# A change to a kernel

A Trainium2 kernel in Tile. Each change is traced through the code before it is run; then its result is given, and at the end why.

## The inputs

From the reference program:

~~~python
D_MODEL = 2048
BATCH = 1
SEQ = 256
DEPTH = 4
N_MIXERS = 4
N_SSD = (DEPTH + 3) // 4
N_FOX = (DEPTH + 2) // 4
N_MLA = (DEPTH + 1) // 4
N_S5 = DEPTH // 4
ALPHA = (2.0 * DEPTH) ** 0.25
BETA = (8.0 * DEPTH) ** -0.25
LN_EPS = 1e-5
RMS_EPS = 1e-6
Q_BLOCK = 128
SSD_EXPAND = 2
SSD_D_INNER = SSD_EXPAND * D_MODEL
SSD_HEADDIM = 64
SSD_HEADS = SSD_D_INNER // SSD_HEADDIM
SSD_GROUPS = 8
SSD_STATE = 128
SSD_CONV = 4
SSD_CHUNK = 128
SSD_CONV_DIM = SSD_D_INNER + 2 * SSD_GROUPS * SSD_STATE
SSD_IN_DIM = SSD_D_INNER + SSD_CONV_DIM + SSD_HEADS
DT_PROJ_SCALE = 0.1
FOX_HEADS = 16
FOX_HEAD_DIM = D_MODEL // FOX_HEADS
FOX_WIDTH = FOX_HEADS * FOX_HEAD_DIM
FOX_IN_DIM = 4 * FOX_WIDTH + FOX_HEADS
FGATE_PROJ_SCALE = 0.1
MLA_HEADS = 16
MLA_Q_RANK = 512
MLA_KV_RANK = 512
MLA_NOPE = 128
MLA_ROPE = 64
MLA_V = 128
MLA_WIDTH = MLA_HEADS * MLA_V
MLA_IN_DIM = MLA_Q_RANK + MLA_KV_RANK + MLA_ROPE + MLA_WIDTH
ROPE_BASE = 10000.0
S5_WIDTH = D_MODEL
S5_GROUP = 16
~~~

The reference program's inputs, by name, type and shape:

~~~text
x: float32 [1, 256, 2048]
positions: int32 [1, 256]
ln_g: float32 [4, 2048]
ln_b: float32 [4, 2048]
ssd_w_in: float32 [1, 2048, 10304]
ssd_conv_w: float32 [1, 4, 6144]
ssd_conv_b: float32 [1, 6144]
ssd_dt_bias: float32 [1, 64]
ssd_a_log: float32 [1, 64]
ssd_d: float32 [1, 64]
ssd_norm_w: float32 [1, 4096]
ssd_w_out: float32 [1, 4096, 2048]
fox_w_in: float32 [1, 2048, 8208]
fox_f_bias: float32 [1, 16]
fox_w_out: float32 [1, 2048, 2048]
mla_w_in: float32 [1, 2048, 3136]
mla_q_norm: float32 [1, 512]
mla_kv_norm: float32 [1, 512]
mla_w_q_up: float32 [1, 512, 3072]
mla_w_kv_up: float32 [1, 512, 4096]
mla_w_out: float32 [1, 2048, 2048]
s5_w_in: float32 [1, 2048, 4096]
s5_lambda_re: float32 [1, 128, 64]
s5_lambda_im: float32 [1, 128, 64]
s5_log_step: float32 [1, 128]
s5_b_re: float32 [1, 128, 64, 16]
s5_b_im: float32 [1, 128, 64, 16]
s5_c_re: float32 [1, 128, 16, 64]
s5_c_im: float32 [1, 128, 16, 64]
s5_d: float32 [1, 2048]
s5_w_glu: float32 [1, 2048, 2048]
s5_b_glu: float32 [1, 2048]
s5_w_out: float32 [1, 2048, 2048]
~~~

## The kernel

This version passes the check below. Parts that the changes do not touch are left out, as marked.

~~~python
import math
from contextlib import ExitStack
import numpy as np
import concourse.bass as bass
import concourse.tile as tile
from concourse import mybir
from concourse.masks import make_identity
F32 = mybir.dt.float32
F32R = mybir.dt.float32r
I32 = mybir.dt.int32
AF = mybir.ActivationFunctionType
ALU = mybir.AluOpType
AX = mybir.AxisListType
PSUM = bass.MemoryType.PSUM
P = 128
T = 256
D = 2048
KB = D // P
# ... lines 19 to 21 left out
BIG = 3.0e38
RSQRT_SEED = float(0x5F3759DF)
class Core:
    def __init__(self, tc, ctx, A):
        self.tc, self.nc, self.A = tc, tc.nc, A
        nc = self.nc
        pool = lambda name, bufs=1, **kw: ctx.enter_context(tc.tile_pool(name=name, bufs=bufs, **kw))
        self.cp = pool("consts")
        self.wp = pool("weights")
        self.hp = pool("hT")
        self.tp = pool("temps", 2)
        self.ps = pool("ps", 4, space=PSUM)
        self.dp = pool("dram", 1, space=bass.MemoryType.DRAM)
# ... lines 35 to 54 stand in the diff
        out = []
        for i in range(2):
            r = self.wp.tile([P, n // 2], F32, tag="raw", bufs=7, name="raw")
            nc.sync.dma_start(r, src[:, i * (n // 2):(i + 1) * (n // 2)])
# ... lines 59 to 65 stand in the diff
        mm = self.nc.tensor.matmul
        mm(ps, s[0], m[0], start=first, stop=False)
        mm(ps, s[0], m[1], start=False, stop=False)
        mm(ps, s[1], m[0], start=False, stop=last)
    def acc(self, name="acc"):
# ... lines 71 to 81 stand in the diff
        for q, src in enumerate(srcs):
            halves = self.block(src, 4 * n)
            steps = [(i, j, t) for i in range(2) for j in range(2) for t in range(2)]
            if tail and q == len(srcs) - 1:
                steps.sort(key=lambda s: s[2])
            for i, j, t in steps:
                kb = 4 * q + 2 * i + j
                a = [x[kb0 + kb][:, t * P:(t + 1) * P] for x in aT]
# ... lines 90 to 96 stand in the diff
        for q, src in enumerate(srcs):
# ... lines 98 to 104 stand in the diff
                        end = kb == 4 * n - 1 and c % 2 == 1
# ... lines 106 to 111 stand in the diff
        seed = self.tp.tile([P, n], I32, tag=tag + "s", name="seed")
        nc.vector.tensor_scalar(seed, v.bitcast(I32), -0.5, RSQRT_SEED, op0=ALU.mult, op1=ALU.add)
        cur = seed.bitcast(F32)
# ... lines 115 to 127 left out
        nc.scalar.activation(e, a, AF.Exp, scale=-1.0)
# ... lines 129 to 142 left out
    def new_yT(self, pool, n=KB):
        yh = [pool.tile([P, T], F32R, name=f"yh{k}") for k in range(n)]
        yl = [pool.tile([P, T], F32R, name=f"yl{k}") for k in range(n)]
        return yh, yl
    def first_hT(self):
        nc, A = self.nc, self.A
        hT = self.new_hT()
        for q in range(4):
            raw = self.wp.tile([P, 4, T], F32, tag="raw", bufs=7, name="xraw")
# ... lines 152 to 156 left out
    def split(self, hi, lo, f):
        self.nc.scalar.copy(hi, f)
        self.nc.vector.tensor_tensor(lo, f, hi, op=ALU.subtract)
    def out_layer(self, li, parts, out=None):
        nc = self.nc
        hres = self.hres
        st = self.tp.tile([P, 2, 4, 6], F32, tag="bnst", name="bnst")
        for cb in range(4):
            ps = parts(cb)
# ... lines 166 to 180 left out
        hT = None if out is not None else self.new_hT()
        for c in range(4):
            cs = slice(c * 512, (c + 1) * 512)
# ... lines 184 to 186 left out
            if hT is not None:
                for half in range(2):
# ... lines 189 to 193 left out
                    for j in range(2):
                        kb = c * 4 + half * 2 + j
                        src = pt[:, j * T:(j + 1) * T]
                        g, b = self.gT[:, li, kb:kb + 1], self.bT[:, li, kb:kb + 1]
                        nc.scalar.activation(hT[0][kb], src, AF.Identity, bias=b, scale=g)
                        f = self.tp.tile([P, T], F32, tag="hf", name="hf")
                        nc.vector.tensor_scalar(f, src, g, b, op0=ALU.mult, op1=ALU.add)
# ... lines 201 to 211 stand in the diff
                eng.tensor_tensor(x, x, gb[0], op=ALU.mult)
                eng.tensor_tensor(x, x, gb[1], op=ALU.add)
                if out is not None:
                    nc.sync.dma_start(out[t * P:(t + 1) * P, cs], x)
        return hT
    def attend(self, lg, V, h, shift=None):
# ... lines 218 to 244 left out
def ssd(C, hT, out):
    nc, A = C.nc, C.A
    mm, tr = nc.tensor.matmul, nc.tensor.transpose
    G, E, NH = 8, 8, 64
    with C.tc.tile_pool(name="ssd", bufs=1) as sp, C.tc.tile_pool(name="ssd_t", bufs=1) as tp:
        arena = C.cp.tile([P, 4096], F32, tag="hres", name="arena")
        small = {}
        for k, shape in (("cw", [P, 48, 4]), ("cb", [P, 48]), ("nw", [P, 32]), ("dtb", [NH, 1]), ("alog", [NH, 1])):
# ... lines 253 to 273 left out
        def conv(src, ti, pool_tag, bufs):
            ps = C.acc("cps")
# ... lines 276 to 284 left out
        def decays():
# ... lines 286 to 295 left out
            for c in range(2):
                cs = slice(c * P, (c + 1) * P)
# ... lines 298 to 304 left out
        for g in range(G):
            zs = arena[:, 2048 + (g % 2) * 1024:2048 + (g % 2 + 1) * 1024].rearrange("p (t f) -> p t f", t=2)
            for t, ps in enumerate(C.proj_tok([A["ssd_z"][g, q] for q in range(4)], hT)):
                nc.scalar.activation(zs[:, t], ps, AF.Tanh, scale=0.5)
                nc.vector.scalar_tensor_tensor(zs[:, t], zs[:, t], 1.0, ps, op0=ALU.add, op1=ALU.mult)
# ... lines 310 to 316 stand in the diff
                nc.gpsimd.partition_broadcast(arena[:, r * 512:(r + 1) * 512], rows[32 * r:32 * r + 1])
            for c in range(2):
                for e in range(E):
# ... lines 320 to 325 left out
            for c in range(2):
                cs = slice(c * P, (c + 1) * P)
# ... lines 328 to 338 left out
            xs = tp.tile([P, 2, 512], F32, tag="xs", name="xs")
# ... lines 340 to 348 left out
            st = tp.tile([P, 512], F32, tag="st", name="st")
# ... lines 350 to 368 left out
            for half in range(2):
                pt = C.aux("ypt")
                for j in range(2):
                    for c in range(2):
                        k0 = (2 * half + j) * P
                        tr(pt[:, j * T + c * P:j * T + (c + 1) * P], xs[:, c, k0:k0 + P], C.ident)
                for j in range(2):
                    kb = 4 * g + 2 * half + j
# ... lines 377 to 389 stand in the diff
            for t in range(2):
                nc.scalar.copy(V[cb][:, t], ps[t])
        v_strip(0)
        fb = fp.tile([H, 1], F32, name="fb")
# ... lines 394 to 413 left out
        for h in range(H):
# ... lines 415 to 421 left out
            for nm in ("fox_q", "fox_k"):
                ps = C.acc(nm)
# ... lines 424 to 428 left out
            zps = C.acc("zps")
            C.proj_T(A["fox_z"][h], hT, zps[:, 0:T])
            th = tp.tile([P, T], F32, tag="th", name="th")
            nc.scalar.activation(th, zps[:, 0:T], AF.Tanh, scale=0.5)
            nc.vector.scalar_tensor_tensor(th, th, 1.0, zps[:, 0:T], op0=ALU.add, op1=ALU.mult)
            ck = tp.tile([P, 2, P], F32, tag="ck", name="ck")
            row = tp.tile([1, T], F32, tag="row", name="row")
# ... lines 436 to 442 stand in the diff
            mm(lps[:, 128:256], q[:, 128:256], k[:, 128:256], start=True, stop=True)
            mm(lps[:, 256:384], q[:, 128:256], k[:, 0:128], start=True, stop=True)
            lg = tp.tile([P, 384], F32, tag="lg", name="lg")
            sc = P ** -0.5
# ... lines 447 to 449 left out
            y = tp.tile([P, T], F32, tag="yf", name="yf")
# ... lines 451 to 466 left out
def mla(C, hT, out):
    nc, A = C.nc, C.A
    H, R, NR = 16, 64, 512
# ... lines 470 to 475 stand in the diff
        nc.gpsimd.dma_start(frq, A["inv_freq"])
        qn = mp.tile([P, 2, 4], F32, name="qn")
        nc.gpsimd.dma_start(qn, A["mla_nT"])
        pos = mp.tile([P, 2], F32, name="pos")
# ... lines 480 to 507 left out
        c0 = 0
        for si, n in enumerate(LAT_STRIPS):
            ps = C.proj_tok([A[f"mla_lat{si}"][q] for q in range(4)], hT, n=n)
# ... lines 511 to 549 left out
        zs = [mp.tile([P, T], F32, name=f"zs{h}") for h in range(H)]
        for h in range(H):
            zps = C.acc("zps")
            C.proj_T(A["mla_z"][h], hT, zps[:, 0:T])
            th = tp.tile([P, T], F32, tag="th", name="th")
# ... lines 555 to 557 left out
        for s in range(2):
            ps = C.proj_tok([A["mla_qr"][s, 0]], latT[0])
# ... lines 560 to 567 left out
        sc = (P + R) ** -0.5
        for g in range(4):
            qs, ks = [], []
# ... lines 571 to 578 left out
            for c in range(4):
# ... lines 580 to 583 left out
                lps = C.aux("lps")
                for d, qt, kt in ((0, 0, 0), (1, 1, 1), (2, 1, 0)):
                    o, a, e = lps[:, d * P:(d + 1) * P], slice(qt * P, (qt + 1) * P), slice(kt * P, (kt + 1) * P)
# ... lines 587 to 593 stand in the diff
                nc.vector.scalar_tensor_tensor(y, o[:, 0:T], 0.5, zs[h], op0=ALU.mult, op1=ALU.mult)
                C.split(yT[0][h], yT[1][h], y)
        return C.out_layer(2, lambda cb: C.proj_tok([A["mla_o"][cb, q] for q in range(4)], yT, tail=cb == 3), out)
LN2_HI = 0.693359375
LN2_LO = math.log(2.0) - LN2_HI
def s5_params(C, sp):
    nc, A = C.nc, C.A
# ... lines 601 to 612 stand in the diff
    s2k, ki = ki, ki.bitcast(I32)
    def expm1(x):
        V.tensor_scalar(x, x, -88.1, 88.8, op0=ALU.max, op1=ALU.min)
        V.tensor_scalar(k, x, 1.0 / math.log(2.0), ROUND, op0=M, op1=Ad)
        V.tensor_scalar(k, k, ROUND, None, op0=Sb)
# ... lines 618 to 625 left out
    V.scalar_tensor_tensor(step, pm, 1.0, s2k, op0=Ad, op1=M)
    V.tensor_tensor(ar, lre, step, op=M)
    V.tensor_tensor(ai, lim, step, op=M)
    expm1(ar)
    V.tensor_tensor(e1, pm, s2k, op=M)
    V.tensor_tensor(er, e1, s2k, op=Ad)
    V.scalar_tensor_tensor(e1, s2k, -1.0, e1, op0=Ad, op1=Ad)
    reduce_angle(nc, r, k, ai)
    h, h2 = ar, ai
    V.tensor_scalar(h, r, 0.5, None, op0=M)
    V.tensor_tensor(h2, h, h, op=M)
# ... lines 637 to 639 left out
    V.scalar_tensor_tensor(sn, sn, 1.0, h, op0=Ad, op1=M)
    V.tensor_scalar(cs, h2, -1.0 / math.factorial(14), None, op0=M)
    for n in (12, 10, 8, 6, 4, 2):
        V.scalar_tensor_tensor(cs, cs, (-1.0) ** (n // 2) / math.factorial(n), h2, op0=Ad, op1=M)
    cm = h
# ... lines 645 to 651 stand in the diff
    V.scalar_tensor_tensor(br, cm, 1.0, er, op0=Ad, op1=M)
    V.scalar_tensor_tensor(bi, sn, -1.0, er, op0=M, op1=M)
    V.scalar_tensor_tensor(u, cm, 1.0, e1, op0=Ad, op1=M)
    V.tensor_tensor(u, u, cm, op=Ad)
    V.tensor_tensor(qr, lre, lre, op=M)
    V.tensor_tensor(qi, lim, lim, op=M)
    V.tensor_tensor(qr, qr, qi, op=Ad)
    V.reciprocal(cs, qr)
    w = e1
    V.tensor_tensor(qr, u, lre, op=M)
    V.scalar_tensor_tensor(w, bi, -1.0, lim, op0=M, op1=M)
    V.tensor_tensor(qr, qr, w, op=Ad)
    V.tensor_tensor(qr, qr, cs, op=M)
    V.scalar_tensor_tensor(qi, bi, -1.0, lre, op0=M, op1=M)
# ... lines 666 to 672 stand in the diff
        G.tensor_tensor(pw[:, n, 0], u, w, op=Sb)
# ... lines 674 to 702 stand in the diff
        G.tensor_tensor(t0[:, :, 0], bre, q(qi), op=M)
        G.tensor_tensor(t1[:, :, 0], bim, q(qr), op=M)
        G.tensor_tensor(bb[:, 1], t0[:, :, 0], t1[:, :, 0], op=Ad)
        d = bd[n % 2]
# ... lines 707 to 888 stand in the diff
def body(tc, A, out, layers=(0, 1, 2, 3)):
    nc = tc.nc
    with ExitStack() as ctx:
# ... lines 892 to 901 stand in the diff
    K, Cn = w.shape
    return np.ascontiguousarray(w.reshape(K // P, P, Cn // m, m).transpose(2, 1, 0, 3).reshape(Cn // m, P, K // P * m))
def k_blocks(w, n=512):
    K, Cn = w.shape
    return np.ascontiguousarray(w.reshape(K // 512, 4, P, Cn // n, n).transpose(3, 0, 2, 1, 4).reshape(Cn // n, K // 512, P, 4 * n))
def prep(inp):
# ... lines 908 to 933 left out
    c0 = 0
# ... lines 935 to 950 left out
    u = w[:, :D].reshape(D, 4, 4, P).transpose(0, 2, 1, 3).reshape(D, D)
    o["s5_u"], o["s5_z"] = k_blocks(u), t_blocks(w[:, D:])
    o["s5_glu"], o["s5_o"] = t_blocks(g["s5_w_glu"][0]), k_blocks(g["s5_w_out"][0])
    o["s5_dT"] = np.ascontiguousarray(g["s5_d"][0].reshape(KB, P).T)
# ... lines 955 to 962 stand in the diff
    o["s5_bc"] = np.ascontiguousarray(np.stack(bc).reshape(4, P, 16, 4, 16).transpose(2, 1, 0, 3, 4))
    return o
def kernel(**inputs):
# ... lines 966 to 969 left out
    A = {k[3:]: nc.dram_tensor(k, v.shape, mybir.dt.from_np(v.dtype), kind="ExternalInput").ap() for k, v in arrays.items()}
# ... lines 971 to 975 left out
~~~

## The check

Each version is built for the chip and then run in the instruction-level simulator with its race detector on. The run must end, and the outputs must be finite and agree with the reference within bounds. A version can fail by a data race, a semaphore race, a deadlock, NaN or inf, wrong values, a read of memory that it has not written, or a refusal by the build. The simulator fills memory that was never written with NaN and refuses most reads of bytes that still belong to an earlier tile. Tile gives a tile its slot at its first write; tiles of one tag take their slots in the order in which the code first writes them, while other ready work may be reordered; a deadlock over slots is found when the kernel is built. The race detector takes semaphore waits and drains, with what follows from them, as order. Queue order serves between TensorE's matmuls and transposes, except in the row-tile case below; on another engine it does not order a compute instruction's write after an earlier compute instruction's read, whatever the distance. It also counts as data races, when nothing orders them, two engines on one PSUM bank and 32-partition quadrant, reads included; two matmuls from different row tiles of one tiling mode into one bank and quadrant; and two Pool instructions in which different Q7 cores both read or both write the same 16 partitions, the cores being counted from each operand's start partition. A wait on an engine's compute instruction covers its earlier compute instructions. Most reads of SBUF or PSUM bytes last written under another tensor's name are refused, padding included.

## Change 1, to the kernel above

~~~diff
--- before.py
+++ after.py
@@ -35,20 +35,23 @@
         self.ident = self.cp.tile([P, P], F32, name="ident")
         make_identity(nc, self.ident)
         self.hres = None
+        self.share_lo = False
         self.gT = self.cp.tile([P, 4, KB], F32, name="gT")
         self.bT = self.cp.tile([P, 4, KB], F32, name="bT")
     def load_small(self):
         nc, A = self.nc, self.A
         nc.gpsimd.dma_start(self.gT, A["ln_gT"])
         nc.gpsimd.dma_start(self.bT, A["ln_bT"])
-    def load_res(self):
+    def load_res(self, src):
         self.hres = self.cp.tile([P, 2, D], F32, tag="hres", name="hres")
-        self.nc.gpsimd.dma_start(self.hres, self.A["x"].rearrange("(t p) d -> p t d", p=P))
-    def causal(self, fill, keep_upper, blocks=2):
-        m = self.cp.tile([P, blocks, P], F32, name="mask_up" if keep_upper else "mask_lo")
+        self.nc.gpsimd.dma_start(self.hres, src.rearrange("(t p) d -> p t d", p=P))
+    def store_res(self):
+        self.res_d = self.dp.tile([T, D], F32, name="res_d")
+        self.nc.gpsimd.dma_start(self.res_d.rearrange("(t p) d -> p t d", p=P), self.hres)
+    def causal(self, pool):
+        m = pool.tile([P, 2, P], F32, name="mask")
         self.nc.gpsimd.memset(m, 0.0)
-        cm, st = (-1, 1) if keep_upper else (1, -1)
-        self.nc.gpsimd.affine_select(m, m, [[0, blocks], [st, P]], ALU.is_ge, fill, base=0, channel_multiplier=cm)
+        self.nc.gpsimd.affine_select(m, m, [[0, 2], [-1, P]], ALU.is_ge, BIG, base=0, channel_multiplier=1)
         return m
     def block(self, src, n=2048):
         nc = self.nc
@@ -59,7 +62,7 @@
             hi = self.wp.tile([P, n // 2], F32R, tag="whi", bufs=4, name="whi")
             lo = self.wp.tile([P, n // 2], F32R, tag="wlo", bufs=4, name="wlo")
             nc.scalar.copy(hi, r)
-            nc.vector.tensor_tensor(lo, r, hi, op=ALU.subtract)
+            (nc.gpsimd if self.share_lo and i else nc.vector).tensor_tensor(lo, r, hi, op=ALU.subtract)
             out.append((hi, lo))
         return out
     def mm3(self, ps, s, m, first, last):
@@ -71,11 +74,15 @@
         return self.ps.tile([P, 512], F32, tag="acc", bufs=4, name=name)
     def aux(self, name="aux"):
         return self.ps.tile([P, 512], F32, tag="aux", bufs=4, name=name)
-    def proj_T(self, src, hT, ps, m=P):
+    def proj_T_steps(self, src, hT, ps, m=P):
         for i, w in enumerate(self.block(src, KB * m)):
             for j in range(8):
                 kb = 8 * i + j
                 self.mm3(ps, [x[:, j * m:(j + 1) * m] for x in w], [x[kb] for x in hT], kb == 0, kb == KB - 1)
+                yield
+    def proj_T(self, src, hT, ps, m=P):
+        for _ in self.proj_T_steps(src, hT, ps, m):
+            pass
     def proj_tok(self, srcs, aT, n=512, kb0=0, nkb=None, tail=False):
         ps = [self.acc("pt0"), self.acc("pt1")]
         nkb = nkb or 4 * len(srcs)
@@ -90,7 +97,7 @@
                 w = [x[:, j * n:(j + 1) * n] for x in halves[i]]
                 self.mm3(ps[t][:, :n], a, w, kb == 0, kb == nkb - 1)
         return ps
-    def proj_Tk(self, srcs, aT, kb0=0):
+    def proj_Tk(self, srcs, aT, each=None):
         ps = [self.acc("pk0"), self.acc("pk1")]
         mm = self.nc.tensor.matmul
         n = len(srcs)
@@ -98,7 +105,7 @@
             for i, w in enumerate(self.block(src)):
                 for j in range(2):
                     kb = 4 * q + 2 * i + j
-                    a = [x[kb0 + kb] for x in aT]
+                    a = [x[kb] for x in aT]
                     for c in range(4):
                         o = ps[c // 2][:, (c % 2) * T:(c % 2 + 1) * T]
                         ws = [x[:, j * 512 + c * P:j * 512 + (c + 1) * P] for x in w]
@@ -106,6 +113,8 @@
                         mm(o, ws[0], a[0], start=kb == 0 and c % 2 == 0, stop=False)
                         mm(o, ws[0], a[1], start=False, stop=False)
                         mm(o, ws[1], a[0], start=False, stop=end)
+                if each is not None:
+                    each()
         return [ps[c // 2][:, (c % 2) * T:(c % 2 + 1) * T] for c in range(4)]
     def rsqrt(self, v, n, tag):
         nc = self.nc
@@ -201,11 +210,10 @@
                         nc.vector.tensor_tensor(hT[1][kb], f, hT[0][kb], op=ALU.subtract)
         for c in range(4):
             cs = slice(c * 512, (c + 1) * 512)
-            gb = []
-            for nm_ in ("ln_g", "ln_b"):
-                bc = self.tp.tile([P, 512], F32, tag=nm_, name=nm_, bufs=1)
-                nc.gpsimd.dma_start(bc, self.A[nm_][li:li + 1, cs].to_broadcast([P, 512]))
-                gb.append(bc)
+            bc = self.wp.tile([P, 2, 512], F32, tag="raw", bufs=7, name="gb")
+            gb = [bc[:, 0], bc[:, 1]]
+            for i, nm_ in enumerate(("ln_g", "ln_b")):
+                nc.gpsimd.dma_start(gb[i], self.A[nm_][li:li + 1, cs].to_broadcast([P, 512]))
             for t in range(2):
                 x = hres[:, t, cs]
                 eng = nc.gpsimd if out is None else nc.vector
@@ -310,7 +318,7 @@
             if g == 0:
                 decays()
             seg = arena[:, 0:2048].rearrange("p (e c l) -> p e c l", e=E, c=2)
-            rows = C.tp.tile([P, 512], F32, tag="ln_g", name="rows", bufs=1)
+            rows = tp.tile([P, 512], F32, tag="rows", name="rows", bufs=1)
             for r in range(4):
                 nc.gpsimd.dma_start(rows[32 * r:32 * r + 1], acsT[g * E + 2 * r:g * E + 2 * r + 2, :])
             for r in range(4):
@@ -377,13 +385,14 @@
                     src, w = pt[:, j * T:(j + 1) * T], nw[:, kb:kb + 1]
                     nc.scalar.activation(yT[0][kb], src, AF.Copy, scale=w)
                     nc.vector.scalar_tensor_tensor(yT[1][kb], src, w, yT[0][kb], op0=ALU.mult, op1=ALU.subtract)
-        C.load_res()
+        C.load_res(A["x"])
         return C.out_layer(0, lambda cb: C.proj_tok([A["ssd_o"][cb, q] for q in range(8)], yT, tail=cb == 3), out)
 def fox(C, hT, out):
     nc, A = C.nc, C.A
     H = 16
     with C.tc.tile_pool(name="fox", bufs=1) as fp, C.tc.tile_pool(name="fox_t", bufs=2) as tp, C.tc.tile_pool(name="s5p", bufs=1) as pp:
         C.lt = tp
+        mask = C.causal(fp)
         V = [fp.tile([P, 2, 512], F32, tag=f"V{g}", name=f"V{g}") for g in range(4)]
         def v_strip(cb):
             ps = C.proj_tok([A["fox_v"][cb, q] for q in range(4)], hT)
@@ -436,7 +445,7 @@
             nc.gpsimd.dma_start(row, cum[h:h + 1, :])
             nc.gpsimd.partition_broadcast(ck.rearrange("p a b -> p (a b)"), row)
             ckm = tp.tile([P, 2, P], F32, tag="ckm", name="ckm")
-            nc.gpsimd.tensor_tensor(ckm, ck, C.mask_lo, op=ALU.add)
+            nc.gpsimd.tensor_tensor(ckm, ck, mask, op=ALU.add)
             lps = C.aux("lps")
             mm = nc.tensor.matmul
             mm(lps[:, 0:128], q[:, 0:128], k[:, 0:128], start=True, stop=True)
@@ -470,6 +479,7 @@
     mm = nc.tensor.matmul
     with C.tc.tile_pool(name="mla", bufs=1) as mp, C.tc.tile_pool(name="mla_t", bufs=2) as tp:
         C.lt = tp
+        mask = C.causal(mp)
         pos_i = mp.tile([P, 2], I32, name="pos_i")
         nc.gpsimd.dma_start(pos_i, A["pos"])
         frq = mp.tile([P, 32], F32, name="frq")
@@ -587,7 +597,7 @@
                     mm(o, q[:, a], k[:, e], start=True, stop=False)
                     mm(o, qr[:, a], kr_[:, e], start=False, stop=True)
                 lg = tp.tile([P, 384], F32, tag="lg", name="lg")
-                nc.vector.scalar_tensor_tensor(lg[:, 0:256], lps[:, 0:256], sc, C.mask_lo.rearrange("p a b -> p (a b)"), op0=ALU.mult, op1=ALU.subtract)
+                nc.vector.scalar_tensor_tensor(lg[:, 0:256], lps[:, 0:256], sc, mask.rearrange("p a b -> p (a b)"), op0=ALU.mult, op1=ALU.subtract)
                 nc.vector.tensor_scalar(lg[:, 256:384], lps[:, 256:384], sc, None, op0=ALU.mult)
                 o = C.attend(lg, V, c)
                 y = tp.tile([P, T], F32, tag="yf", name="yf")
@@ -601,12 +611,12 @@
     V, G = nc.vector, nc.gpsimd
     M, Ad, Sb = ALU.mult, ALU.add, ALU.subtract
     NJ = 64
-    C.W_d = C.dp.tile([16, P, 1024], F32, name="W_d")
-    C.P_d = C.dp.tile([16, P, 1024], F32, name="P_d")
-    C.T_d = C.dp.tile([16, 8, 16, 8, P], F32, name="T_d")
-    C.A_d = C.dp.tile([P, 4, NJ], F32, name="A_d")
-    work = sp.tile([P, 16, NJ], F32, tag="wt", name="work")
-    lre, lim, ls, k, r, pm, ki, ar, ai, e1, er, sn, cs, u = (work[:, i] for i in range(14))
+    C.W_d = C.dp.tile([4, 2, P, 2, 512], F32, name="W_d")
+    C.P_d = C.dp.tile([4, 2, 64, 4, 4, 2, 64], F32, name="P_d")
+    C.T_d = C.dp.tile([4, 2, 4, 16, 4, 4, 64], F32, name="T_d")
+    C.A_d = C.dp.tile([P, 4, 2, 2, NJ], F32, name="A_d")
+    work = [sp.tile([P, 8, NJ], F32, tag="st", name="work", bufs=2) for _ in range(2)]
+    lre, lim, ls, k, r, pm, ki, ar, ai, e1, er, sn, cs, u = (work[i // 8][:, i % 8] for i in range(14))
     qr, qi = sp.tile([P, NJ], F32, name="qr"), sp.tile([P, NJ], F32, name="qi")
     for t, n in ((lre, "s5_lre"), (lim, "s5_lim"), (ls, "s5_ls")):
         G.dma_start(t, A[n])
@@ -645,7 +655,7 @@
     V.scalar_tensor_tensor(cm, sn, -2.0, sn, op0=M, op1=M)
     V.scalar_tensor_tensor(sn, cs, 1.0, sn, op0=Ad, op1=M)
     V.tensor_scalar(sn, sn, 2.0, None, op0=M)
-    pw = sp.tile([P, 9, 2, NJ], F32, name="pw")
+    pw = sp.tile([P, 5, 2, NJ], F32, name="pw")
     V.memset(pw[:, 0, 0], 1.0)
     V.memset(pw[:, 0, 1], 0.0)
     br, bi = pw[:, 1, 0], pw[:, 1, 1]
@@ -666,7 +676,7 @@
     V.tensor_tensor(w, u, lim, op=M)
     V.tensor_tensor(qi, qi, w, op=Sb)
     V.tensor_tensor(qi, qi, cs, op=M)
-    for n in range(2, 9):
+    for n in range(2, 5):
         a, b = pw[:, n - 1, 0], pw[:, n - 1, 1]
         G.tensor_tensor(u, a, br, op=M)
         G.tensor_tensor(w, b, bi, op=M)
@@ -674,29 +684,44 @@
         G.tensor_tensor(u, a, bi, op=M)
         G.tensor_tensor(w, b, br, op=M)
         G.tensor_tensor(pw[:, n, 1], u, w, op=Ad)
-    a8 = sp.tile([P, 4, NJ], F32, tag="pn", name="a8")
-    for n in range(2):
-        G.tensor_copy(a8[:, n], pw[:, 8, 0])
-    G.tensor_copy(a8[:, 2], pw[:, 8, 1])
-    G.tensor_scalar(a8[:, 3], pw[:, 8, 1], -1.0, 0.0, op0=M, op1=Ad)
-    nc.sync.dma_start(C.A_d, a8)
-    zero = sp.tile([P, 1024], F32, tag="st", name="zero")
+    for n in range(4):
+        at = sp.tile([P, 2, 2, NJ], F32, tag="pn", name="at", bufs=2)
+        for c in range(2):
+            G.tensor_copy(at[:, 0, c], pw[:, 4, 0] if n == 0 else qa[0])
+        if n == 0:
+            qa, qb = (u, pm), (k, r)
+            G.tensor_copy(qa[0], pw[:, 4, 0])
+            G.tensor_copy(qa[1], pw[:, 4, 1])
+        G.tensor_copy(at[:, 1, 0], qa[1])
+        G.tensor_scalar(at[:, 1, 1], qa[1], -1.0, 0.0, op0=M, op1=Ad)
+        nc.sync.dma_start(C.A_d[:, n], at)
+        if n < 3:
+            G.tensor_tensor(qb[0], qa[0], pw[:, 4, 0], op=M)
+            G.tensor_tensor(w, qa[1], pw[:, 4, 1], op=M)
+            G.tensor_tensor(qb[0], qb[0], w, op=Sb)
+            G.tensor_tensor(qb[1], qa[0], pw[:, 4, 1], op=M)
+            G.tensor_tensor(w, qa[1], pw[:, 4, 0], op=M)
+            G.tensor_tensor(qb[1], qb[1], w, op=Ad)
+            qa, qb = qb, qa
+    zero = sp.tile([P, 512], F32, tag="wt", name="zero", bufs=2)
     G.memset(zero, 0.0)
-    for n in range(16):
-        nc.sync.dma_start(C.T_d[n].rearrange("s i a b -> (s i) (a b)"), zero)
+    for f in range(4):
+        for k in range(2):
+            nc.sync.dma_start(C.T_d[f].rearrange("e s i h b f -> (e s i) (h b f)")[:, k * 512:(k + 1) * 512], zero)
     bd = [sp.tile([P, 4, 2, 32], F32, name=f"bd{n}") for n in range(2)]
     for t in bd:
         G.memset(t, 0.0)
     yield
     for n in range(16):
+        ft, gh = n // 4, n % 4
         js = slice(4 * n, 4 * n + 4)
-        bc = sp.tile([P, 4, 4, 16], F32, tag="bc", name="bc")
+        bc = sp.tile([P, 4, 4, 16], F32, tag="bc", name="bc", bufs=2)
         nc.sync.dma_start(bc, A["s5_bc"][n])
         bre, bim, cre, cim = (bc[:, i] for i in range(4))
         q = lambda x: x[:, js, None].to_broadcast([P, 4, 16])
         bb = sp.tile([P, 2, 4, 16], F32, tag="bb", name="bb")
-        t0 = sp.tile([P, 4, 9, 16], F32, tag="t0", name="t0")
-        t1 = sp.tile([P, 4, 9, 16], F32, tag="t1", name="t1")
+        t0 = sp.tile([P, 4, 5, 16], F32, tag="t0", name="t0")
+        t1 = sp.tile([P, 4, 5, 16], F32, tag="t1", name="t1")
         G.tensor_tensor(t0[:, :, 0], bre, q(qr), op=M)
         G.tensor_tensor(t1[:, :, 0], bim, q(qi), op=M)
         G.tensor_tensor(bb[:, 0], t0[:, :, 0], t1[:, :, 0], op=Sb)
@@ -707,182 +732,233 @@
         for b in range(2):
             rows = slice(64 * b, 64 * b + 64)
             G.tensor_copy(d[rows, :, :, 16 * b:16 * b + 16], bb[rows].rearrange("p c j i -> p j c i"))
-        def outer(dst, re, im, nk, rev, swap):
-            pk = pw[:, 0:8][:, ::-1] if rev else pw
+        def outer(dst, re, im, nk, rev):
+            pk = pw[:, 0:4][:, ::-1] if rev else pw
             L = lambda c: pk[:, :, c, js].rearrange("p k j -> p j k")[:, :, :, None].to_broadcast([P, 4, nk, 16])
             X = lambda x: x[:, :, None, :].to_broadcast([P, 4, nk, 16])
             a, b = t0[:, :, 0:nk], t1[:, :, 0:nk]
             G.tensor_tensor(a, L(0), X(re), op=M)
             G.tensor_tensor(b, L(1), X(im), op=M)
-            G.tensor_tensor(dst[:, :, 0], a, b, op=Ad)
+            G.tensor_tensor(dst[:, 0], a, b, op=Ad)
             a, b = t0[:, :, 0:nk], t1[:, :, 0:nk]
             G.tensor_tensor(a, L(0), X(im), op=M)
             G.tensor_tensor(b, L(1), X(re), op=M)
-            if swap:
-                G.tensor_tensor(dst[:, :, 1], b, a, op=Sb)
+            if rev:
+                G.tensor_tensor(dst[:, 1], a, b, op=Sb)
             else:
-                G.tensor_tensor(dst[:, :, 1], a, b, op=Sb)
-        st = sp.tile([P, 4, 2, 8, 16], F32, tag="st", name="wn")
-        outer(st, bb[:, 0], bb[:, 1], 8, True, False)
-        wt = sp.tile([P, 4, 2, P], F32, tag="wt", name="wt")
-        for jj in range(2):
-            wp = C.aux("wp").rearrange("p (j b c f) -> p j b c f", j=2, b=2, c=2)
-            for j in range(2):
+                G.tensor_tensor(dst[:, 1], b, a, op=Sb)
+        st = sp.tile([P, 2, 4, 4, 16], F32, tag="st", name="wn", bufs=2)
+        outer(st, bb[:, 0], bb[:, 1], 4, True)
+        wp = C.aux("wp").rearrange("p (q b c f) -> p q b c f", q=2, b=2, c=2)
+        for qq in range(2):
+            for c in range(2):
+                nc.tensor.transpose(wp[:, qq, :, c, :], st[:, c, 2 * qq:2 * qq + 2].rearrange("p e s i -> p (e s i)"), C.ident)
+        wt = sp.tile([P, 512], F32, tag="wt", name="wt", bufs=2)
+        nc.scalar.copy(wt, wp.rearrange("p q b c f -> p (q b c f)"))
+        nc.sync.dma_start(C.W_d[ft, gh // 2, :, gh % 2], wt)
+        pn = sp.tile([P, 2, 4, 5, 16], F32, tag="pn", name="pn", bufs=2)
+        outer(pn, cre, cim, 5, False)
+        for c in range(2):
+            for b in range(2):
+                nc.sync.dma_start(C.P_d[ft, c, :, gh, :, b], pn[64 * b:64 * b + 64, c, :, 1:5].rearrange("p j r i -> p j (r i)"))
+        kp = C.aux("kp")
+        for e in range(2):
+            for qq in range(2):
                 for c in range(2):
-                    nc.tensor.transpose(wp[:, j, :, c, :], st[:, 2 * jj + j, c].rearrange("p s i -> p (s i)"), C.ident)
-            nc.scalar.copy(wt[:, 2 * jj:2 * jj + 2].rearrange("p j b f -> p (j b f)"), wp.rearrange("p j b c f -> p (j b c f)"))
-        nc.sync.dma_start(C.W_d[n], wt.rearrange("p j b f -> p (j b f)"))
-        pn = sp.tile([P, 4, 2, 9, 16], F32, tag="pn", name="pn")
-        outer(pn, cre, cim, 9, False, True)
-        nc.sync.dma_start(C.P_d[n].rearrange("p (a f) -> p a f", a=8), pn[:, :, :, 1:9].rearrange("p j c r i -> p (j c) (r i)"))
-        kp = C.aux("kp")
-        for j in range(4):
-            for c in range(2):
-                nc.tensor.matmul(kp[:, j * 32:(j + 1) * 32], pn[:, j, c, 0:8].rearrange("p r i -> p (r i)"), d[:, j, c], start=c == 0, stop=c == 1)
-        ks = sp.tile([P, 2, P], F32, tag="ks", name="ks")
-        V.tensor_copy(ks[:, 0], kp[:, 0:P])
-        nc.tensor.transpose(kp[:, 128:256], ks[:, 0], C.ident)
-        V.tensor_copy(ks[:, 1], kp[:, 128:256])
-        for s in range(8):
-            nc.sync.dma_start(C.T_d[n, s].rearrange("i a f -> a i f")[:, :, s * 16:], ks[:, 1, 0:(8 - s) * 16])
+                    nc.tensor.matmul(kp[64 * e:64 * e + 64, qq * 32:(qq + 1) * 32], pn[:, c, 2 * qq + e, 0:4].rearrange("p r i -> p (r i)"),
+                                     d[:, 2 * qq + e, c], start=c == 0, stop=c == 1)
+        ks = sp.tile([P, 64], F32, tag="ks", name="ks", bufs=2)
+        V.tensor_copy(ks, kp[:, 0:64])
+        nc.tensor.transpose(kp[0:64, 128:256], ks, C.ident)
+        kt = sp.tile([64, 2, 64], F32, tag="kt", name="kt", bufs=2)
+        V.tensor_copy(kt, kp[0:64, 128:256].rearrange("p (e f) -> p e f", e=2))
+        for s in range(4):
+            for e in range(2):
+                nc.sync.dma_start(C.T_d[ft, e, s, :, gh].rearrange("i b f -> b i f")[:, :, s * 16:], kt[:, e, 0:(4 - s) * 16])
         yield
 def s5(C, hT, out):
     nc, A = C.nc, C.A
     mm, tr = nc.tensor.matmul, nc.tensor.transpose
-    L, NC = 8, 32
+    L, NC = 4, 64
     if C.W_d is None:
         with C.tc.tile_pool(name="s5p", bufs=1) as pp:
             for _ in s5_params(C, pp):
                 pass
+    C.store_res()
     with C.tc.tile_pool(name="s5", bufs=1) as sp, C.tc.tile_pool(name="s5_t", bufs=1) as tp:
         dT = sp.tile([P, KB], F32, name="dT")
         bg = sp.tile([P, KB], F32, name="bg")
         nc.gpsimd.dma_start(dT, A["s5_dT"])
         nc.gpsimd.dma_start(bg, A["s5_bgT"])
-        a8 = sp.tile([P, 4, 64], F32, name="a8s")
-        nc.gpsimd.dma_start(a8, C.A_d)
-        X = sp.tile([P, NC + 1, 2, 64], F32, name="X")
-        nc.gpsimd.memset(X[:, 0], 0.0)
+        a4 = sp.tile([P, 4, 2, 2, 4, 16], F32, name="a4s")
+        nc.gpsimd.dma_start(a4.rearrange("p n k c f j -> p (n k c f j)"), C.A_d.rearrange("p n k c j -> p (n k c j)"))
+        X = [C.cp.tile([P, 2, 2, 16, NC], F32, tag="hres", name="X0"), sp.tile([P, 2, 2, 16, NC], F32, name="X1")]
         uX, U = [], []
         def mats(src):
             t = C.wp.tile([P, 1024], F32, tag="raw", bufs=7, name="mats")
             nc.sync.dma_start(t, src)
             return t
-        for ft in range(4):
+        def scan(hf):
+            x = X[hf].rearrange("p c f j (m k) -> p c f j m k", k=4)
+            v = nc.vector
+            def mac(dst, src, n, fs, w):
+                shape = [P, 2, 16 * len(fs)] + ([w] if w else [])
+                f0, f1 = 2 * hf + fs[0], 2 * hf + fs[-1] + 1
+                ar, ai = (a4[:, n, i, :, f0:f1].rearrange("p c f j -> p c (f j)") for i in range(2))
+                if w:
+                    ar, ai = (z[:, :, :, None].to_broadcast(shape) for z in (ar, ai))
+                t = tp.tile([P, 2, 512], F32, tag="sc", name="sc", bufs=2)
+                size = 32 * len(fs) * (w or 1)
+                t0, t1 = ((t[:, i, 0:size].rearrange("p (c j m) -> p c j m", c=2, m=w) if w else
+                           t[:, i, 0:size].rearrange("p (c j) -> p c j", c=2)) for i in range(2))
+                v.tensor_tensor(t0, src, ar, op=ALU.mult)
+                v.tensor_tensor(t1, src[:, ::-1], ai, op=ALU.mult)
+                v.tensor_tensor(t0, t0, t1, op=ALU.add)
+                v.tensor_tensor(dst, dst, t0, op=ALU.add)
+            for k in range(1, 4):
+                for f in range(2):
+                    mac(x[:, :, f, :, :, k], x[:, :, f, :, :, k - 1], 0, (f,), 16)
+                    yield
+            fj = lambda m: x[:, :, :, :, m, 3].rearrange("p c f j -> p c (f j)")
+            for m in range(1, 16):
+                mac(fj(m), fj(m - 1), 3, (0, 1), 0)
+                if m % 2:
+                    yield
+            for k in range(3):
+                for f in range(2):
+                    mac(x[:, :, f, :, 1:, k], x[:, :, f, :, 0:15, 3], k, (f,), 15)
+                    yield
+        def u_strip(ft, each):
             x = sp.tile([P, L, 4, NC], F32, tag=f"ux{ft}", name=f"ux{ft}")
-            for gq, ps in enumerate(C.proj_Tk([A["s5_u"][ft, q] for q in range(4)], hT)):
-                eng = nc.scalar.copy if gq % 2 else nc.vector.tensor_copy
-                eng(x[:, :, gq], ps.rearrange("p (c s) -> p s c", s=L))
-            ut = tp.tile([P, 8, L, 16], F32, tag="ut", name="ut")
-            for hf in range(2):
+            for gq, ps in enumerate(C.proj_Tk([A["s5_u"][ft, q] for q in range(4)], hT, each)):
+                nc.scalar.copy(x[:, :, gq], ps.rearrange("p (c s) -> p s c", s=L))
+            ut = tp.tile([P, 2, 8, L, 16], F32, tag="ut", name="ut")
+            for hq in range(2):
                 tp1 = C.aux("tp1")
-                for s in range(4):
-                    tr(tp1[:, s * P:(s + 1) * P], x[:, 4 * hf + s].rearrange("p a c -> p (a c)"), C.ident)
-                src = tp1.rearrange("p (s g i) -> p s g i", s=4, g=8)
-                dst = ut[:, :, 4 * hf:4 * hf + 4].rearrange("p g s i -> p s g i")
-                (nc.scalar.copy if hf else nc.vector.tensor_copy)(dst, src)
-            un = sp.tile([P, 8, P], F32, tag=f"un{ft}", name=f"un{ft}")
-            for hf in range(2):
+                for s in range(L):
+                    tr(tp1[:, s * P:(s + 1) * P], x[:, s, 2 * hq:2 * hq + 2].rearrange("p a c -> p (a c)"), C.ident)
+                src = tp1.rearrange("p (s g i) -> p s g i", s=L, g=8)
+                nc.vector.tensor_copy(ut[:, hq].rearrange("p g s i -> p s g i"), src)
+            un = sp.tile([P, 4, 4, NC], F32, tag=f"un{ft}", name=f"un{ft}")
+            for hq in range(2):
                 tp2 = C.aux("tp2")
                 for g in range(4):
-                    tr(tp2[:, g * P:(g + 1) * P], ut[:, 4 * hf + g].rearrange("p s i -> p (s i)"), C.ident)
-                (nc.scalar.copy if hf else nc.vector.tensor_copy)(un[:, 4 * hf:4 * hf + 4].rearrange("p g c -> p (g c)"), tp2)
+                    tr(tp2[:, g * P:(g + 1) * P], ut[:, hq, 2 * g:2 * g + 2].rearrange("p e s i -> p (e s i)"), C.ident)
+                nc.scalar.copy(un[:, :, 2 * hq:2 * hq + 2].rearrange("p g a c -> p g (a c)"), tp2.rearrange("p (g c) -> p g c", g=4))
             uX.append(x)
             U.append(un)
-            for hf in range(2):
-                vp = C.aux("vp")
-                for g2 in range(2):
-                    w = mats(C.W_d[4 * ft + 2 * hf + g2]).rearrange("p (g q b c f) -> p g q b c f", g=2, q=2, b=2, c=2)
-                    for g in range(2):
-                        for q in range(2):
-                            for c in range(2):
-                                for b in range(2):
-                                    gi = 2 * g2 + g
-                                    c0 = ((gi * 2 + q) * 2 + c) * NC
-                                    mm(vp[64 * b:64 * b + 64, c0:c0 + NC], w[:, g, q, b, c],
-                                       un[:, 4 * hf + gi, (2 * q + b) * NC:(2 * q + b + 1) * NC], start=True, stop=True)
-                src = vp.rearrange("p (j c k) -> p c j k", j=8, c=2)
-                j0 = (8 * ft + 4 * hf) * 2
-                dst = X[:, 1:, :, j0:j0 + 8].rearrange("p k c j -> p c j k")
-                for c in range(2):
-                    (nc.scalar.copy if c else nc.vector.tensor_copy)(dst[:, c], src[:, c])
-        def scan():
-            ar2, ai2 = a8[:, 0:2], a8[:, 2:4]
-            for c in range(NC - 1):
-                p, n = X[:, c + 1], X[:, c + 2]
-                t = tp.tile([P, 2, 2, 64], F32, tag="sc", name="sc", bufs=2)
-                nc.vector.tensor_tensor(t[:, 0], p, ar2, op=ALU.mult)
-                nc.vector.tensor_tensor(t[:, 1], p[:, ::-1], ai2, op=ALU.mult)
-                nc.vector.tensor_tensor(t[:, 0], t[:, 0], t[:, 1], op=ALU.add)
-                nc.vector.tensor_tensor(n, n, t[:, 0], op=ALU.add)
-        scan()
-        zs = [sp.tile([P, T], F32, name=f"zs{k}") for k in range(KB)]
-        def z_tile(kb):
-            zps = C.acc("zps")
-            C.proj_T(A["s5_z"][kb], hT, zps[:, 0:T])
-            th = tp.tile([P, T], F32, tag="th", name="th", bufs=2)
-            nc.scalar.activation(th, zps[:, 0:T], AF.Tanh, scale=0.5)
-            nc.vector.scalar_tensor_tensor(zs[kb], th, 1.0, zps[:, 0:T], op0=ALU.add, op1=ALU.mult)
-        for kb in range(KB):
-            z_tile(kb)
-        yh, yl = [None] * KB, [None] * KB
-        for ft in range(4):
-            yt = tp.tile([P, L, 8, 16], F32, tag="ut", name="yt")
-            yp = [C.aux("yp0"), C.aux("yp1")]
-            for n2 in range(4):
-                n = 4 * ft + n2
-                tm = mats(C.T_d[n].rearrange("s i a b -> (s i) (a b)")).rearrange("p (g q b f) -> p g q b f", g=2, q=2, b=2)
-                pm = mats(C.P_d[n]).rearrange("p (g q c f) -> p g q c f", g=2, q=2, c=2)
+            for h2 in range(2):
+                w = mats(C.W_d[ft, h2].rearrange("p g f -> p (g f)")).rearrange("p (g q b c f) -> p g q b c f", g=2, q=2, b=2, c=2)
+                vp = [C.aux("vp0"), C.aux("vp1")]
                 for g in range(2):
-                    g8 = 2 * n2 + g
-                    j = (8 * ft + g8) * 2
                     for q in range(2):
-                        o = [yp[b][:, (g8 * 2 + q) * NC:(g8 * 2 + q + 1) * NC] for b in range(2)]
-                        for b in range(2):
-                            mm(o[b], tm[:, g, q, b], U[ft][:, g8, (2 * q + b) * NC:(2 * q + b + 1) * NC], start=True, stop=False)
                         for c in range(2):
                             for b in range(2):
-                                rows = slice(64 * b, 64 * b + 64)
-                                mm(o[b], pm[rows, g, q, c], X[rows, 0:NC, c, j + q], start=False, stop=c == 1)
-            ys = tp.tile([P, 8, 2, 2, NC], F32, tag="ys", name="ys")
-            for b in range(2):
-                src = yp[b].rearrange("p (g q c) -> p (g q) c", g=8, q=2)
-                (nc.scalar.copy if b else nc.vector.tensor_copy)(ys[:, :, :, b].rearrange("p g q c -> p (g q) c"), src)
-            for hf in range(2):
-                yp2 = C.aux("yp2")
+                                for e in range(2):
+                                    rows = slice(64 * e, 64 * e + 64)
+                                    c0 = ((g * 2 + q) * 2 + c) * NC
+                                    mm(vp[e][64 * b:64 * b + 64, c0:c0 + NC], w[rows, g, q, b, c], un[rows, 2 * h2 + g, 2 * q + b],
+                                       start=True, stop=True)
+                for e in range(2):
+                    src = vp[e].rearrange("p (j c k) -> p j c k", j=4, c=2)
+                    dst = X[ft // 2][:, :, ft % 2, 8 * h2 + e:8 * h2 + 8:2].rearrange("p c j k -> p j c k")
+                    (nc.scalar.copy if e else nc.vector.tensor_copy)(dst, src)
+        u_strip(0, None)
+        u_strip(1, None)
+        C.share_lo = True
+        sa, sb = scan(0), scan(1)
+        u_strip(2, lambda: next(sa, None))
+        u_strip(3, lambda: next(sa, None))
+        for _ in sa:
+            pass
+        zs = [sp.tile([P, 4, T], F32, tag=f"zs{k}", name=f"zs{k}") for k in range(4)]
+        zs = [zs[k // 4][:, k % 4] for k in range(KB)]
+        def z_tiles():
+            for kb in range(KB):
+                zps = C.acc("zps")
+                yield from C.proj_T_steps(A["s5_z"][kb], hT, zps[:, 0:T])
+                th = tp.tile([P, T], F32, tag="th", name="th", bufs=3)
+                nc.scalar.activation(th, zps[:, 0:T], AF.Tanh, scale=0.5)
+                nc.vector.scalar_tensor_tensor(zs[kb], th, 1.0, zps[:, 0:T], op0=ALU.add, op1=ALU.mult)
+        yh, yl = [None] * KB, [None] * KB
+        def y_tiles():
+            for ft in range(4):
+                xs = sp.tile([P, 2, 16, NC], F32, tag="xs", name="xs")
+                for b in range(2):
+                    for c in range(2):
+                        nc.sync.dma_start(xs[64 * c:64 * c + 64, b], X[ft // 2][64 * b:64 * b + 64, c, ft % 2])
+                tm = mats(C.T_d[ft].rearrange("e s i h b f -> (e s i) (h b f)")).rearrange("p (g q b f) -> p g q b f", g=4, q=2, b=2)
+                yp = [C.aux("yp0"), C.aux("yp1")]
                 for g in range(4):
-                    tr(yp2[:, g * P:(g + 1) * P], ys[:, 4 * hf + g].rearrange("p q b c -> p (q b c)"), C.ident)
-                src = yp2.rearrange("p (g r i) -> p g r i", g=4, r=L)
-                dst = yt[:, :, 4 * hf:4 * hf + 4].rearrange("p r g i -> p g r i")
-                (nc.scalar.copy if hf else nc.vector.tensor_copy)(dst, src)
-            yf = [tp.tile([P, T], F32, tag=f"yf{gq}", name=f"yf{gq}") for gq in range(4)]
-            for hf in range(2):
-                yp3 = C.aux("yp3")
-                for r in range(4):
-                    tr(yp3[:, r * P:(r + 1) * P], yt[:, 4 * hf + r].rearrange("p g i -> p (g i)"), C.ident)
-                src = yp3.rearrange("p (r a c) -> p a r c", r=4, a=4)
+                    if g % 2 == 0:
+                        pm = mats(C.P_d[ft].rearrange("c p h j b f -> (c p) h (j b f)")[:, g:g + 2]).rearrange(
+                            "p (g q e b f) -> p g q e b f", g=2, q=2, e=2, b=2)
+                    for q in range(2):
+                        for b in range(2):
+                            for e in range(2):
+                                rows = slice(64 * e, 64 * e + 64)
+                                c0 = ((g % 2) * 4 + 2 * q + b) * NC
+                                o = yp[g // 2][rows, c0:c0 + NC]
+                                mm(o, tm[rows, g, q, b], U[ft][rows, g, 2 * q + b], start=True, stop=False)
+                                mm(o[:, 1:], pm[:, g % 2, q, e, b], xs[:, b, 4 * g + 2 * q + e, 0:NC - 1], start=False, stop=True)
+                            yield
+                ys = tp.tile([P, 4, 4, NC], F32, tag="sc", name="ys", bufs=2)
+                for k in range(2):
+                    (nc.scalar.copy if k else nc.vector.tensor_copy)(ys[:, 2 * k:2 * k + 2].rearrange("p g a c -> p (g a c)"), yp[k])
+                yt = tp.tile([P, 2, L, 8, 16], F32, tag="ut", name="yt")
+                for hq in range(2):
+                    yp2 = C.aux("yp2")
+                    for g in range(4):
+                        tr(yp2[:, g * P:(g + 1) * P], ys[:, g, 2 * hq:2 * hq + 2].rearrange("p a c -> p (a c)"), C.ident)
+                    src = yp2.rearrange("p (g r i) -> p g r i", g=8, r=L)
+                    (nc.scalar.copy if hq else nc.vector.tensor_copy)(yt[:, hq].rearrange("p r g i -> p g r i"), src)
+                yf = [tp.tile([P, T], F32, tag=f"yf{gq}", name=f"yf{gq}") for gq in range(4)]
+                for hq in range(2):
+                    yp3 = C.aux("yp3")
+                    for r in range(L):
+                        tr(yp3[:, r * P:(r + 1) * P], yt[:, hq, r].rearrange("p g i -> p (g i)"), C.ident)
+                    src = yp3.rearrange("p (r a c) -> p a r c", r=L, a=2)
+                    for a in range(2):
+                        gq = 2 * hq + a
+                        kb = 4 * gq + ft
+                        dst = yf[gq].rearrange("p (c r) -> p r c", r=L)
+                        nc.vector.scalar_tensor_tensor(dst, uX[ft][:, :, gq], dT[:, kb:kb + 1], src[:, a], op0=ALU.mult, op1=ALU.add)
+                h4 = sp.tile([P, 4, T], F32R, tag=f"ux{ft}", name=f"yh4{ft}")
+                l4 = sp.tile([P, 4, T], F32R, tag=f"un{ft}", name=f"yl4{ft}")
                 for gq in range(4):
                     kb = 4 * gq + ft
-                    dst = yf[gq].rearrange("p (c r) -> p r c", r=L)[:, 4 * hf:4 * hf + 4]
-                    nc.vector.scalar_tensor_tensor(dst, uX[ft][:, 4 * hf:4 * hf + 4, gq], dT[:, kb:kb + 1], src[:, gq], op0=ALU.mult, op1=ALU.add)
-            h4 = sp.tile([P, 4, T], F32R, tag=f"ux{ft}", name=f"yh4{ft}")
-            l4 = sp.tile([P, 4, T], F32R, tag=f"un{ft}", name=f"yl4{ft}")
-            for gq in range(4):
-                kb = 4 * gq + ft
-                yh[kb], yl[kb] = h4[:, gq], l4[:, gq]
-                nc.scalar.activation(yf[gq], yf[gq], AF.Gelu_apprx_tanh)
-                C.split(yh[kb], yl[kb], yf[gq])
+                    yh[kb], yl[kb] = h4[:, gq], l4[:, gq]
+                    nc.scalar.activation(yf[gq], yf[gq], AF.Gelu_apprx_tanh)
+                    C.split(yh[kb], yl[kb], yf[gq])
+                yield
+        zg, yg = z_tiles(), y_tiles()
+        for i in range(4 * 16):
+            next(zg)
+            if i % 5 == 4:
+                next(sb, None)
+        n = 0
+        for i, _ in enumerate(zg):
+            if i % 5 == 4:
+                next(sb, None)
+            while n * 192 < i * 68:
+                next(yg, None)
+                n += 1
+        for _ in yg:
+            pass
+        C.share_lo = False
         y2 = C.new_hT()
+        order = [4 * gq + ft for ft in range(4) for gq in range(4)]
         for kb in range(KB):
             gps = C.acc("gps")
             C.proj_T(A["s5_glu"][kb], (yh, yl), gps[:, 0:T])
-            s = tp.tile([P, T], F32, tag="th", name="sg", bufs=2)
+            s = tp.tile([P, T], F32, tag="th", name="sg", bufs=3)
             nc.scalar.activation(s, gps[:, 0:T], AF.Sigmoid, bias=bg[:, kb:kb + 1])
-            y = tp.tile([P, T], F32, tag="yg", name="yg", bufs=2)
+            y = tp.tile([P, T], F32, tag="th", name="yg", bufs=3)
             nc.vector.tensor_tensor(y, yh[kb], yl[kb], op=ALU.add)
             nc.vector.scalar_tensor_tensor(s, s, 0.5, zs[kb], op0=ALU.mult, op1=ALU.mult)
             nc.vector.tensor_tensor(y, y, s, op=ALU.mult)
             C.split(y2[0][kb], y2[1][kb], y)
+        C.load_res(C.res_d)
         return C.out_layer(3, lambda cb: C.proj_tok([A["s5_o"][cb, q] for q in range(4)], y2, tail=cb == 3), out)
 LAT_STRIPS = (364, 362, 362)
 LAYERS = {0: ssd, 1: fox, 2: mla, 3: s5}
@@ -892,10 +968,9 @@
         C = Core(tc, ctx, A)
         hT = C.first_hT()
         if layers[0] != 0:
-            C.load_res()
+            C.load_res(A["x"])
         C.load_small()
         C.W_d = None
-        C.mask_lo = C.causal(BIG, False)
         for n, li in enumerate(layers):
             hT = LAYERS[li](C, hT, out if n == len(layers) - 1 else None)
 def t_blocks(w, m=P):
@@ -955,8 +1030,8 @@
     o["s5_bgT"] = np.ascontiguousarray(g["s5_b_glu"][0].reshape(KB, P).T)
     def pairs(a):
         r = a.shape[2:]
-        a = a.reshape((2, 2, 32, 64) + r)
-        return np.ascontiguousarray(np.moveaxis(a, (1, 3, 2, 0), (0, 1, 2, 3)).reshape((P, 64) + r))
+        a = a.reshape((2, 2, 16, 2, 64) + r)
+        return np.ascontiguousarray(np.moveaxis(a, (1, 4, 2, 0, 3), (0, 1, 2, 3, 4)).reshape((P, 64) + r))
     o["s5_lre"], o["s5_lim"] = pairs(g["s5_lambda_re"][0]), pairs(g["s5_lambda_im"][0])
     o["s5_ls"] = pairs(np.broadcast_to(g["s5_log_step"][0][:, None], (P, 64)))
     bc = [pairs(g["s5_b_re"][0]), pairs(g["s5_b_im"][0])] + [pairs(g[k][0].transpose(0, 2, 1)) for k in ("s5_c_re", "s5_c_im")]
~~~

### Trace

1. The diff in order.
- `Core`: `share_lo`; `load_res(src)`; `store_res` to DRAM tile `res_d`; `causal(pool)` makes one mask.
- `block`: second `lo` may go to GpSimd. `proj_T` becomes a generator; `proj_Tk` gets `each`.
- `out_layer`: gamma and beta move to one `raw` tile.
- ssd: `rows` moves to its own tag. fox, mla: own `mask`.
- `s5_params`: chunk length 8 becomes 4; DRAM shapes change; `work` shares tag `st`; four powers in `A_d`; new W, P, T layouts.
- `s5`: `X0` in tag `hres`, `X1` new; hierarchical scan; interleaved `z_tiles` and `y_tiles`; `load_res(C.res_d)`.
- `pairs`: new order.

2. Mask. Before, `keep_upper=False` gave `cm, st = (1, -1)` and fill BIG; now `[[0, 2], [-1, P]]`, `channel_multiplier=1`, BIG. The mask is the same. Any call of `causal` in a left-out ssd line cannot be judged.

3. `hres` slot. Does X0 overwrite the residual? `store_res` reads `hres` into `res_d` before X0's first write (in `u_strip(0)`), so X0 must wait for that DMA. X0 is 2*2*16*64 = 4096 floats, the size of `[P, 2, D]`. The last X0 reads are the `xs` DMAs of ft 0 and 1; `load_res(C.res_d)` comes after them in code. The final `out_layer` reads the new `hres`. The release chain has no cycle.

4. `s5_params` tags. `work` holds both `st` slots. The A loop uses u (13), pm (5), k (3), r (4) and w = e1 (9), all before the first `wn`, so both free themselves. `qa` for n=0 is not evaluated before it is set. `at` is 256 floats in a `pn` slot of 640. `A_d[:, n]` holds the power 4(n+1): 4, 8, 12, 16.

5. Signs. `bi` is minus sine, so `pw` holds the conjugate. `outer` for W (`rev`) gives `a - b`, as `swap=False` did; P gives `b - a`, as `swap=True` did. `at[:, 1, 0] = qa[1]` and its negative sit where a8[2] and a8[3] did. Nothing flips.

6. Index order. `pairs`: group = q*64 + b*32 + 2n + e, j = 4n + 2q + e. n = 4*ft + gh, g8 = 2g + e. The W write `[ft, gh // 2, :, gh % 2]` matches the read (g q b c f). `dst` `8*h2+e:8*h2+8:2` gives 8h2 + 4g + 2q + e, as `xs` index `4*g+2*q+e` reads it. T: row qq*32 + 16b + i of `kt` lands at b index 2q + b, which is `tm[rows, g, q, b]`; columns from s*16 take lags 0 to 3-s, and the zero DMAs cover the rest (2 x 512 columns). P stores powers 1 to 4.

7. `mats` of P: the source is `[128, 2, 512]`, the tile `[P, 1024]`. Is the shape refused? The unchanged `dma_start(rows[32 * r:32 * r + 1], acsT[...2 rows])` moves [2, 256] into [1, 512], so equal counts with unequal shapes can build. The T write, [4, 16, F] from [64, F], has the same form.

8. Scan. First: k = 1 to 3 with power 4, w = 16, size 512. Middle: m = 1 to 15, slot 3, power 16, size 64. Last: k = 0, 1, 2 with power 4(k+1) from block m-1, w = 15, size 480. All fit `[P, 2, 512]`. The state before chunk c is needed: `o[:, 1:]` takes `xs[..., 0:NC - 1]`, and chunk 0 has zero state. Every operand has at most three free dims. `sa` gets 16 calls and is then exhausted by `for _ in sa`; `sb` makes 20 yields: 12 calls in the first 64 steps, the rest by about i = 44, while ft 2 begins near n = 34, i = 96. The code thus traces every write of X1 before its read.

9. PSUM row tiles. V: e picks rows 64e and bank `vp[e]`, so two row tiles never share a bank. Y: `o = yp[g // 2][rows, ...]`; row tile 0 writes quadrants 0 and 1, row tile 64 quadrants 2 and 3 of one bank. The Trainium skill puts the hazard at one bank and quadrant, and these differ. The K=128 matmul that follows is of another tiling mode, in TensorE queue order. Each group opens and ends before the next `start` in its quadrants, so the zero region the skill describes clears only finished bits. Column 0 is written by the first matmul alone, hence not stale.
`kp`: e selects column tiles with full K; the transpose overwrites columns 128 to 255 of partitions 0 to 63 after the copy of 0 to 63, and Tile serializes the bank.

10. Slots in the interleave. `tm` lives over 16 y steps, about 45 z steps, or about 6 `raw` tiles plus two `pm`. Do seven slots lock? Slots come from a free pool: `tm` and one `pm` hold two, and five go on circulating, each freed by its split into `hi`/`lo`. aux holds two for `yp` and leaves two for yp2 and yp3. `sc`: one scan temporary at a time plus `ys`. `th`, three slots: s1 takes the third, y1 waits only for iteration 0's end. z steps: 64 + 192 = 256 = 16*16; y yields: 4*17 = 68, and the trailing loop drains the rest.

11. Reuse under new names. `h4` takes `ux{ft}` after the four `scalar_tensor_tensor` reads; `l4` takes `un{ft}` after the matmuls. Both are fully written by `split`, 1024 floats each. `yt` in `ut`, and `ys` in `sc`, are fully written before reading.

12. GpSimd. `lo` from `r` and `hi`: all SBUF, 128 partitions from 0. The A-loop ops are SBUF too. No Pool operand is in PSUM.

13. Space in s5, bytes per partition. consts: 512+256+256+16384 = 17408. weights: 28672+16384+16384 = 61440. hT: 32768 if single-buffered. s5: 128+4096+16384*4+8192 = 77952 (X1, ux, un, zs at 16384 each). s5_t: 8192+4096+3072+4096 = 19456. Temps seen: bnst 384, hf 2048. Sum 211456, against about 208 KiB. The passing code sums to 204800 likewise. About 1,400 bytes remain for temps in left-out lines; those seen (`rsqrt` seeds) are a few bytes wide, so it fits, narrowly. In ssd, fox and mla the removed 4096 for ln_g/ln_b and 1024 for the mask exceed `rows` (2048) or the mask added back.

14. Weighing. No printed line yields an unordered access, a cycle or a wrong index. The riskiest new access is two row tiles in one `yp` bank, closed by `o = yp[g // 2][rows, c0:c0 + NC]`, which keeps them in different quadrants. The residual risk is the thin space margin of step 13. The expectation is that the version will pass.

Verdict before the run: it passes the check (chance of passing: 77 in 100).

### Result

The version passed the check.

## Why change 1 passed

A near version was refused by the build:

~~~text
ValueError: Not enough space for pool "s5_t" with 20 kb per partition, max_allocated=0 in MemoryType.SB. There was 18.40625 kb per partition left
  Pool allocated at kernel.py:787
  line 1048, in kernel: body(tc, A, out)
  line 966, in body: with ExitStack() as ctx:
~~~

From that version to this one (the hunks that bear on the fault; 4 others are left out):

~~~diff
--- before.py
+++ after.py
@@ -49,9 +49,8 @@
         self.res_d = self.dp.tile([T, D], F32, name="res_d")
         self.nc.gpsimd.dma_start(self.res_d.rearrange("(t p) d -> p t d", p=P), self.hres)
-    def causal(self, fill, keep_upper, blocks=2):
-        m = self.cp.tile([P, blocks, P], F32, name="mask_up" if keep_upper else "mask_lo")
+    def causal(self, pool):
+        m = pool.tile([P, 2, P], F32, name="mask")
         self.nc.gpsimd.memset(m, 0.0)
-        cm, st = (-1, 1) if keep_upper else (1, -1)
-        self.nc.gpsimd.affine_select(m, m, [[0, blocks], [st, P]], ALU.is_ge, fill, base=0, channel_multiplier=cm)
+        self.nc.gpsimd.affine_select(m, m, [[0, 2], [-1, P]], ALU.is_ge, BIG, base=0, channel_multiplier=1)
         return m
     def block(self, src, n=2048):
@@ -877,5 +878,5 @@
                 zps = C.acc("zps")
                 yield from C.proj_T_steps(A["s5_z"][kb], hT, zps[:, 0:T])
-                th = tp.tile([P, T], F32, tag="th", name="th", bufs=4)
+                th = tp.tile([P, T], F32, tag="th", name="th", bufs=3)
                 nc.scalar.activation(th, zps[:, 0:T], AF.Tanh, scale=0.5)
                 nc.vector.scalar_tensor_tensor(zs[kb], th, 1.0, zps[:, 0:T], op0=ALU.add, op1=ALU.mult)
@@ -951,7 +952,7 @@
             gps = C.acc("gps")
             C.proj_T(A["s5_glu"][kb], (yh, yl), gps[:, 0:T])
-            s = tp.tile([P, T], F32, tag="th", name="sg", bufs=4)
+            s = tp.tile([P, T], F32, tag="th", name="sg", bufs=3)
             nc.scalar.activation(s, gps[:, 0:T], AF.Sigmoid, bias=bg[:, kb:kb + 1])
-            y = tp.tile([P, T], F32, tag="th", name="yg", bufs=4)
+            y = tp.tile([P, T], F32, tag="th", name="yg", bufs=3)
             nc.vector.tensor_tensor(y, yh[kb], yl[kb], op=ALU.add)
             nc.vector.scalar_tensor_tensor(s, s, 0.5, zs[kb], op0=ALU.mult, op1=ALU.mult)
@@ -971,5 +972,4 @@
         C.load_small()
         C.W_d = None
-        C.mask_lo = C.causal(BIG, False)
         for n, li in enumerate(layers):
             hT = LAYERS[li](C, hT, out if n == len(layers) - 1 else None)
~~~

The easiest place to break was SBUF space in s5. The message gives the rule: the pool must fit in what is left per partition.

In the near version `s5_t` holds `sc` 8192, `ut` 4096, four `yf` tags 4096 and `th` with `bufs=4` 4096. That is 20480 bytes, the message's 20 kb, against 18.40625 KiB or 18848 bytes left: 1632 too many.

Two of the printed edits free space. `th` goes to `bufs=3`, so the pool needs 19456 bytes. `m = pool.tile([P, 2, P], F32, name="mask")` replaces the mask in `consts`, freeing 1024 bytes while s5 runs. By that arithmetic 19872 bytes are left and 416 stay free; no message prints this. Either edit alone still fails: 20480 against 19872, or 19456 against 18848 (not run).

Three `th` slots suffice: the second `y` takes a slot that the first iteration frees. The two row tiles in one `yp` bank stay in different quadrants through `o = yp[g // 2][rows, c0:c0 + NC]`, consistent with the Trainium skill's bank and quadrant rule.

On a chip. No chip run of this version is shown, and a pass in the simulator leaves that open.

The trace in hindsight. The forecast was right. Step 13 decided it, with step 9 closing the riskiest access. Step 1 slips: `proj_T_steps` is the generator, and `proj_T` stays a plain method that drains it. The sums recount: 77952 for s5, 19456 for `s5_t`, 211456 in all, 204800 for the earlier kernel, about 1,400 to the limit. Its method also places the near version at 213504, which is about 700 over about 212,800 before any unseen tile.

Step 13's "so it fits, narrowly" rested on left-out lines; the message implies that unseen tiles or padding take about 1,000 of the about 1,400 bytes. It also assumed `hT` single-buffered. Step 7 leaned on the unprinted shape of `acsT`, and step 2 left open a `causal` call in unseen ssd lines. The pass settles these doubts, and the slot question of step 10.

To carry over. When a change enlarges a layer's pools close to the SBUF limit, add every tag as bytes times `bufs`, together with the constants that stay allocated through that layer. A mask kept in `consts` or one more buffer of a temporary can decide the build.
